# Transformer layer with gated delta rule, compressed attention and split-precision matmuls

A Trainium2 kernel in Tile, and a series of changes to it. Each change is traced through the code, then its result is given.

The kernel streams each weight unit from HBM through the sync queue into `raw` tiles, and `split` turns each quarter into a high part `wh` (ScalarE) and a low part `wl` (VectorE). The block loop keeps splits `LOOK` = 6 blocks ahead of the TensorE work, which accumulates the four quarters of most units in one PSUM tile. After a quarter that has an entry in the unit's `evac`, that generator is put in `pend` and started once `R` is done, and `step_tasks` resumes every live generator once per step, so that convolution, delta rule, attention and merge work interleaves with the weight stream. Short-lived buffers come from tagged pools with a fixed number of slots, and `tc.manual_schedule()` keeps each engine's instructions in the order of the code. Dependencies between accesses to a tile are tracked and turned into semaphore waits.

## The inputs

The reference program's inputs, by name, type and shape:

~~~text
x: float32 [1, 256, 2048]
rel_table: float32 [32, 8]
ln1_w: float32 [1, 2048]
w_in: float32 [1, 2048, 10792]
cmp_pe_k: float32 [1, 32, 128]
cmp_pe_v: float32 [1, 32, 128]
cmp_w1_k: float32 [1, 4096, 256]
cmp_w2_k: float32 [1, 256, 128]
cmp_w1_v: float32 [1, 4096, 256]
cmp_w2_v: float32 [1, 256, 128]
conv_w: float32 [1, 4, 3072]
a_log: float32 [1, 8]
dt_bias: float32 [1, 8]
gdn_norm_w: float32 [1, 128]
w_pa: float32 [1, 1024, 2048]
w_pb: float32 [1, 1024, 2048]
w_o: float32 [1, 2048, 2048]
ln2_w: float32 [1, 2048]
w_up: float32 [1, 2048, 8192]
w_down: float32 [1, 8192, 2048]
ln_f_w: float32 [2048]
~~~

## The kernel

This version passes the check below.

~~~python
import math
from contextlib import ExitStack
import numpy as np
import concourse.bass as bass
import concourse.tile as tile
from concourse import mybir
import concourse._compat as _compat
def _warn_once_fixed(msg, *args, **kwargs):
    kwargs.pop("level", None)
_compat.warn_once_per_call_stack = _warn_once_fixed
_compat.log.warn_once_per_call_stack = _warn_once_fixed
F32 = mybir.dt.float32
FR = mybir.dt.float32r
BF = mybir.dt.bfloat16
AF = mybir.ActivationFunctionType
OP = mybir.AluOpType
AX = mybir.AxisListType
T = 256
D = 2048
KD = D // 128
H = 8
HD = 128
EPS = 1e-6
NEG = -1e30
NCMP = 15
LOOK = 6
NRAW = 6
VEC_LN, VEC_CONV, VEC_NORM, VEC_ADT, VEC_PE, VEC_W2 = 0, 48, 144, 145, 161, 225
NVEC = 737
SCALE = HD ** -0.5
class Unit:
    def __init__(self, src, gemm, evac=None, cols=2048, prep=None):
        self.src, self.gemm, self.evac, self.cols, self.prep = src, gemm, evac or {}, cols, prep
def build(tc, xt, lnv, vecs, rel, onehot, win, wsm, wc, wpab, wo, wup, wdn, out):
    nc = tc.nc
    ctx = ExitStack()
    V, S, G, PE = nc.vector, nc.scalar, nc.gpsimd, nc.tensor
    cst = ctx.enter_context(tc.tile_pool(name="cst", bufs=1))
    dram = ctx.enter_context(tc.tile_pool(name="dr", bufs=1, space=bass.MemoryType.DRAM))
    stream = ctx.enter_context(tc.tile_pool(name="stream", bufs=1))
    tmp = ctx.enter_context(tc.tile_pool(name="tmp", bufs=1))
    hold = ctx.enter_context(tc.tile_pool(name="hold", bufs=1))
    psum = ctx.enter_context(tc.tile_pool(name="psum", bufs=1, space=bass.MemoryType.PSUM))
    ctx.enter_context(tc.manual_schedule())
    def sideps(name="sp"):
        return psum.tile([128, 512], F32, name=name, tag="side", bufs=4)
    def gps(name="gp"):
        return psum.tile([128, 512], F32, name=name, tag="gemm", bufs=3)
    def act(o, i, f, **kw):
        return S.activation(o, i, f, **kw)
    raws = {}
    units = []
    blocks = []
    def load(u, q, n=2):
        un = units[u]
        w = un.cols // 4
        if q % 2 == 0:
            raws[u, q // 2] = stream.tile([128, 2 * w], F32, name="raw", tag="raw", bufs=NRAW)
        o = (q % 2) * w
        nc.sync.dma_start(out=raws[u, q // 2][:, o:o + n * w], in_=un.src[:, q * w:(q + n) * w])
    whs, wls = {}, {}
    def split(b):
        u, q = blocks[b]
        w = units[u].cols // 4
        raw = raws[u, q // 2][:, (q % 2) * w:(q % 2) * w + w]
        wh = whs[b] = stream.tile([128, w], FR, name="wh", tag="wh", bufs=LOOK + 1)
        wl = wls[b] = stream.tile([128, w], FR, name="wl", tag="wl", bufs=LOOK + 1)
        act(wh, raw, AF.Copy)
        V.tensor_tensor(wl, raw, wh.bitcast(F32), op=OP.subtract)
    lnt = cst.tile([128, 3, KD], F32, name="lnt")
    nc.scalar.dma_start(out=lnt, in_=lnv)
    xT = hold.tile([128, KD, T], F32, name="xT", tag="o32")
    ln1, ln2, lnf = lnt[:, 0], lnt[:, 1], lnt[:, 2]
    xs = hold.tile([128, KD, 2 * T], FR, name="xs", tag="xs")
    vec = cst.tile([128, NVEC], F32, name="vec")
    ident = cst.tile([128, 128], F32, name="ident")
    identb = cst.tile([128, 128], BF, name="identb")
    ones = cst.tile([128, 128], F32, name="ones")
    tri = cst.tile([128, 128], F32, name="tri")
    strict = cst.tile([128, 128], F32, name="strict")
    maskneg = cst.tile([128, 128], BF, name="maskneg")
    lmask = cst.tile([128, 3, 128], F32, name="lmask")
    id16 = cst.tile([16, 16, 16], F32, name="id16")
    sel = cst.tile([60, 30], F32, name="sel")
    half = cst.tile([128, 2], F32, name="half")
    mhalf = cst.tile([128, 2], F32, name="mhalf")
    cpad = [cst.tile([128, 260], F32, name=f"cpad{i}") for i in range(3)]
    pcs = [cst.tile([128, 2, 128], F32, name=f"pc{i}") for i in range(2)]
    kall = cst.tile([128, 2, 527], F32, name="kall")
    vall = cst.tile([128, 2, 2, 2, 128], F32, name="vall")
    vcp = cst.tile([128, 2, 128], F32, name="vcp")
    tabl = cst.tile([33, 8], F32, name="tabl")
    zs = cst.tile([128, T], F32, name="zs")
    R = cst.tile([128, T], F32, name="R")
    R2 = R
    sqs = cst.tile([128, T], F32, name="sqs")
    gb = cst.tile([128, 2, 40], F32, name="gb")
    gg = cst.tile([128, 2, 8], F32, name="gg")
    eG = cst.tile([128, 8], F32, name="eG")
    neG = cst.tile([128, 8], F32, name="neG")
    eR = cst.tile([128, 8], F32, name="eR")
    tvec = dram.tile([8, 512], F32, name="tvec")
    tskew = dram.tile([128, 8, 512], F32, name="tskew")
    ldr = [dram.tile([128, 2, 128], F32, name=f"ldr{i}") for i in range(3)]
    zdr = [dram.tile([128, 2, 128], F32, name=f"zdr{i}") for i in range(3)]
    G.memset(half, 0.5)
    def consts_pool():
        G.memset(ones, 1.0)
        G.memset(zs, 0.0)
        G.memset(mhalf, -0.5)
        G.affine_select(ident, ones, pattern=[[1, 128]], compare_op=OP.is_equal, fill=0.0, base=0,
                        channel_multiplier=-1)
        G.affine_select(tri, ones, pattern=[[1, 128]], compare_op=OP.is_ge, fill=0.0, base=0,
                        channel_multiplier=-1)
        G.affine_select(strict, ones, pattern=[[-1, 128]], compare_op=OP.is_gt, fill=0.0, base=0,
                        channel_multiplier=1)
        G.affine_select(maskneg, zs[:, :128], pattern=[[1, 128]], compare_op=OP.is_ge, fill=NEG, base=0,
                        channel_multiplier=-1)
        G.affine_select(id16, ones[:16, :].rearrange("p (a b) -> p a b", a=8)[:, 0:1, :].to_broadcast([16, 16, 16]),
                        pattern=[[1, 16], [-1, 16]], compare_op=OP.is_equal, fill=0.0, base=0,
                        channel_multiplier=0)
        G.tensor_copy(identb, ident)
        G.memset(lmask, 0.0)
        for b in range(4):
            G.memset(lmask[32 * b:32 * b + 16, 0, 32 * b + 16:32 * b + 32], -1.0)
        for b in range(2):
            G.memset(lmask[64 * b:64 * b + 32, 1, 64 * b + 32:64 * b + 64], -1.0)
        G.memset(lmask[0:64, 2, 64:128], -1.0)
        for c in cpad:
            G.memset(c[:, 0:4], 0.0)
        for p in pcs:
            G.memset(p, 0.0)
        G.tensor_tensor(sel, ident[:60, 0:30], ident[:60, 30:60], op=OP.add)
    def row_stat(sq, dst, power):
        ps = sideps()
        for c in range(2):
            PE.matmul(ps[:, c * 128:(c + 1) * 128], sq[:, c * 128:(c + 1) * 128], ones, start=True, stop=True)
        col = tmp.tile([128, 2], F32, name="rc", tag="rc", bufs=2)
        V.tensor_scalar(col, ps[:, 0:256:128], 1.0 / D, EPS, op0=OP.mult, op1=OP.add)
        if power == -0.5:
            G.tensor_tensor(col, col, mhalf, op=OP.pow)
            yield
        else:
            V.reciprocal(col, col)
        dg = tmp.tile([128, 2, 128], F32, name="dg", tag="dg", bufs=1)
        for c in range(2):
            V.tensor_scalar(dg[:, c], ident, col[:, c:c + 1], None, op0=OP.mult)
        yield
        ps = sideps()
        PE.matmul(ps[:, :T], ones, dg.rearrange("p c t -> p (c t)"), start=True, stop=True)
        act(dst, ps[:, :T], AF.Copy)
    tasks = []
    def spawn(gen):
        tasks.append(gen)
    def start(gen):
        tasks.append(gen)
        advance(gen)
    def advance(g):
        try:
            next(g)
        except StopIteration:
            tasks.remove(g)
    def step_tasks():
        cnt["step"] += 1
        for g in list(tasks):
            advance(g)
    def mm3(ps, wh, wl, rhs, M, first, last):
        for j, r in enumerate(rhs):
            PE.matmul(ps[:M, :], wh[:, j * M:(j + 1) * M], r, start=(first and j == 0), stop=False)
            PE.matmul(ps[:M, :T], wl[:, j * M:(j + 1) * M], r[:, :T], start=False, stop=(last and j == 3))
    def dense(rhs, M=128, nq=4, tag=None):
        st = {}
        def gemm(q, wh, wl):
            if q % nq == 0:
                st["ps"] = gps() if tag is None else psum.tile([128, 512], F32, name="gp", tag=tag, bufs=1)
            mm3(st["ps"], wh, wl, [rhs(4 * q + j) for j in range(4)], M, q % nq == 0, q % nq == nq - 1)
            return st["ps"]
        return gemm
    def xsr(k):
        return xs[:, k, :]
    def psum_add(ps, M=128):
        a = tmp.tile([128, T], F32, name="a", tag="a", bufs=2)
        act(a[:M], ps[:M, T:2 * T], AF.Copy)
        t = tmp.tile([128, T], F32, name="t", tag="t", bufs=2)
        V.tensor_tensor(t[:M], ps[:M, :T], a[:M], op=OP.add)
        return t
    pool_a2 = tc.alloc_tile_pool(name="pa2", bufs=1)
    pool_a1 = tc.alloc_tile_pool(name="pa1", bufs=1)
    PG1 = {0: 6, .5: 8, 1: 12, 2: 6, 3: 1}
    PG2 = {0: 4, 1: 6, 1.5: 2, 2: 4, 3: 2, 4: 1}
    def page(shape, dt=F32, name="pg", kb=1):
        return pool_a1.tile(shape, dt, name=name, tag=f"g{int(2 * kb)}", bufs=PG1[kb])
    def pagea(shape, dt=F32, name="pg", kb=1):
        return pool_a2.tile(shape, dt, name=name, tag=f"a{int(2 * kb)}", bufs=PG2[kb])
    osp = {}
    th = {}
    pp = {}
    gk, gv, gz, qt, kc, vraw = {}, {}, {}, {}, {}, {}
    cnt = {"cp": 0, "pc": 0, "at": 0, "step": 0, "last": -9}
    done = set()
    def ev_gdn(h, which):
        def ev(ps):
            t = psum_add(ps)
            cp = cpad[cnt["cp"] % 3]
            cnt["cp"] += 1
            V.tensor_tensor(cp[:, 3:259], t, R, op=OP.mult)
            yield
            cw = vec[:, VEC_CONV:VEC_CONV + 96].rearrange("p (u j) -> p u j", j=4)[:, which * 8 + h, :]
            y = page([128, T], name="y")
            act(y, cp[:, 0:T], AF.Copy, scale=cw[:, 0:1])
            yield
            for j in range(1, 4):
                V.scalar_tensor_tensor(y, cp[:, j:j + T], cw[:, j:j + 1], y, op0=OP.mult, op1=OP.add)
            yield
            e = page([128, T], name="e")
            act(e, y, AF.Tanh)
            yield
            if which == 2:
                o = gv[h] = page([128, T], name="gv")
            else:
                if h not in gk:
                    gk[h] = page([128, 2, T], name="gkq", kb=2)
                o = gk[h][:, 1 - which, :]
            V.scalar_tensor_tensor(o, e, 1.0, y, op0=OP.add, op1=OP.mult)
            if which == 2:
                spawn(gdn(h))
        return ev
    def ev_z(h):
        def ev(ps):
            t = psum_add(ps)
            z = page([128, T], name="z")
            V.scalar_tensor_tensor(z, t, 0.5, R, op0=OP.mult, op1=OP.mult)
            yield
            e = page([128, T], name="ez")
            act(e, z, AF.Tanh)
            yield
            V.scalar_tensor_tensor(z, e, 1.0, z, op0=OP.add, op1=OP.mult)
            gz[h] = z
        return ev
    def ev_small(ps):
        t = psum_add(ps, 40)
        s = page([128, T], name="sm")
        V.tensor_tensor(s[:40], t[:40], R[:40], op=OP.mult)
        yield
        yield
        yield from small(s)
    def small(s):
        yield
        ps = sideps()
        for c in range(2):
            PE.transpose(ps[:, c * 40:(c + 1) * 40], s[:40, c * 128:(c + 1) * 128], ident[:40, :40])
        n = page([128, 2, 40], name="smn")
        V.tensor_copy(n.rearrange("p c k -> p (c k)"), ps[:, :80])
        act(gb, n, AF.Tanh, scale=0.5)
        V.tensor_scalar(gb, gb, 0.5, 0.5, op0=OP.mult, op1=OP.add)
        dtb = vec[:, VEC_ADT + 8:VEC_ADT + 16].rearrange("p (o h) -> p o h", o=1).to_broadcast([128, 2, 8])
        nal = page([128, 8], name="nal", kb=0)
        act(nal, vec[:, VEC_ADT:VEC_ADT + 8], AF.Exp)
        V.tensor_scalar(nal, nal, -1.0, None, op0=OP.mult)
        a = page([128, 2, 8], name="sa", kb=0)
        V.tensor_tensor(a, n[:, :, 24:32], dtb, op=OP.add)
        m = page([128, 6, 2, 8], name="sw")
        ab, e, y, dl, ln, ry = (m[:, i] for i in range(6))
        V.tensor_scalar(ab, a, 0.0, None, op0=OP.min)
        V.tensor_scalar(dl, a, 0.0, None, op0=OP.max)
        V.tensor_tensor(ab, ab, dl, op=OP.subtract)
        act(e, ab, AF.Exp)
        V.tensor_scalar(y, e, 1.0, None, op0=OP.add)
        act(ln, y, AF.Ln)
        V.reciprocal(ry, y)
        V.tensor_scalar(y, y, -1.0, None, op0=OP.add)
        V.tensor_tensor(e, e, y, op=OP.subtract)
        V.tensor_tensor(e, e, ry, op=OP.mult)
        V.tensor_tensor(ln, ln, e, op=OP.add)
        V.tensor_tensor(ln, ln, dl, op=OP.add)
        V.tensor_tensor(gg, ln, nal.rearrange("p (o h) -> p o h", o=1).to_broadcast([128, 2, 8]), op=OP.mult)
        yield
        yield
        yield
        yield
        ps = sideps()
        PE.matmul(ps[:, 0:8], tri, gg[:, 1, :], start=True, stop=True)
        PE.matmul(ps[:, 8:16], strict, gg[:, 0, :], start=True, stop=True)
        act(eG, ps[:, 0:8], AF.Exp)
        act(eR, ps[:, 8:16], AF.Exp)
        V.tensor_scalar(neG, eG, -1.0, None, op0=OP.mult)
        done.add("small")
    def gdn(h):
        while "small" not in done:
            yield
        def flat(t):
            return t.rearrange("p c t -> p (c t)")
        kq, vT = gk[h], gv[h]
        e1 = page([128, 2, 128], name="e1")
        for c in range(2):
            V.tensor_scalar(e1[:, c], strict, gg[:, c, h:h + 1], None, op0=OP.mult)
        yield
        pT = sideps("pT")
        for i in range(4):
            PE.transpose(pT[:, i * 128:(i + 1) * 128], kq[:, i // 2, (i % 2) * 128:(i % 2) * 128 + 128], ident)
        sq = page([128, 128], name="sq", kb=.5)
        ss = page([128, 16], name="ss", kb=0)
        for i in range(4):
            act(sq, pT[:, i * 128:(i + 1) * 128], AF.Square, accum_out=ss[:, i:i + 1])
        kn = page([128, 128], name="kn", kb=.5)
        V.tensor_copy(kn, pT[:, 0:128])
        yield
        V.tensor_scalar(ss[:, 4:8], ss[:, 0:4], EPS, None, op0=OP.add)
        V.reciprocal(ss[:, 10:12], ss[:, 4:6])
        V.tensor_tensor(ss[:, 10:12], ss[:, 10:12], gb[:, :, 32 + h], op=OP.mult)
        V.tensor_tensor(ss[:, 12:13], ss[:, 10:11], eR[:, h:h + 1], op=OP.mult)
        V.tensor_scalar(ss[:, 6:8], ss[:, 6:8], HD * EPS, EPS, op0=OP.mult, op1=OP.add)
        G.tensor_tensor(ss[:, 8:10], ss[:, 4:6], half, op=OP.pow)
        G.tensor_scalar(kn, kn, ss[:, 12:13], None, op0=OP.mult)
        pD = sideps("pD")
        PE.matmul(pD[:, :256], identb, maskneg.rearrange("p (o t) -> p o t", o=1).to_broadcast([128, 2, 128]),
                  start=True, stop=False)
        for c in range(2):
            PE.matmul(pD[:, c * 128:(c + 1) * 128], e1[:, c], tri, start=False, stop=(c == 1))
        dec = page([128, 2, 128], name="dec")
        act(flat(dec), pD[:, :256], AF.Exp)
        yield
        pK = sideps("pK")
        for c in range(2):
            PE.matmul(pK[:, c * 256:(c + 1) * 256], kq[:, 0, c * 128:(c + 1) * 128],
                      kq[:, :, c * 128:(c + 1) * 128], start=True, stop=True)
        lq = page([128, 2, 2, 128], name="lq", kb=2)
        for c in range(2):
            V.scalar_tensor_tensor(lq[:, c], pK[:, c * 256:(c + 1) * 256].rearrange("p (a t) -> p a t", a=2),
                                   ss[:, 10 + c:11 + c],
                                   dec[:, c:c + 1, :].to_broadcast([128, 2, 128]), op0=OP.mult, op1=OP.mult)
        ld, zd = ldr[h % 3], zdr[h % 3]
        nc.sync.dma_start(out=ld, in_=lq[:, :, 0, :])
        def diag(t, c):
            return bass.AP(tensor=t.tensor, offset=t.offset + c * 128, ap=[[16 * 256 + 16, 8], [256, 16], [1, 16]])
        fs = page([16, 3, 256], name="fs", kb=3)
        lb, tb, ft = (fs[:, i].rearrange("p (a b) -> p a b", a=16) for i in range(3))
        for c in range(2):
            nc.sync.dma_start(out=lb[c * 8:(c + 1) * 8], in_=diag(ld, c))
        yield
        pV = sideps("pV")
        for c in range(2):
            PE.transpose(pV[:, c * 128:(c + 1) * 128], vT[:, c * 128:(c + 1) * 128], ident)
        vs = page([128, 2, 128], name="vs")
        for c in range(2):
            act(vs[:, c], pV[:, c * 128:(c + 1) * 128], AF.Copy, scale=ss[:, 8 + c:9 + c])
        for _ in range(3):
            yield
        G.tensor_copy(tb, id16)
        for j in range(15):
            n, w = j + 1, 15 - j
            G.tensor_tensor(ft[:, :n, :w], tb[:, :n, j:j + 1].to_broadcast([16, n, w]),
                            lb[:, j:j + 1, j + 1:].to_broadcast([16, n, w]), op=OP.mult)
            G.tensor_tensor(tb[:, :n, j + 1:], tb[:, :n, j + 1:], ft[:, :n, :w], op=OP.subtract)
            if j % 2:
                yield
        yield
        yield
        yield
        for c in range(2):
            nc.sync.dma_start(out=diag(zd, c), in_=tb[c * 8:(c + 1) * 8])
        xt_ = page([128, 2, 128], name="xt")
        nc.sync.dma_start(out=xt_, in_=zd)
        for _ in range(6):
            yield
        lms = []
        for lev in range(3):
            lm = page([128, 2, 128], name="lm")
            G.tensor_tensor(lm, lq[:, :, 0, :], lmask[:, lev:lev + 1, :].to_broadcast([128, 2, 128]), op=OP.mult)
            lms.append(lm)
            if lev == 0:
                pX = sideps("pX")
                for c in range(2):
                    PE.transpose(pX[:, c * 128:(c + 1) * 128], xt_[:, c], ident)
                xm = page([128, 2, 128], name="xm")
                act(flat(xm), pX[:, :256], AF.Copy)
            yield
            pA = sideps("pA")
            for c in range(2):
                PE.matmul(pA[:, c * 128:(c + 1) * 128], lm[:, c], xm[:, c], start=True, stop=True)
            am = page([128, 2, 128], name="am")
            act(flat(am), pA[:, :256], AF.Copy)
            yield
            pB = sideps("pB")
            for c in range(2):
                PE.matmul(pB[:, c * 128:(c + 1) * 128], am[:, c], xt_[:, c], start=True, stop=True)
            if lev < 2:
                for c in range(2):
                    PE.matmul(pB[:, 256 + c * 128:384 + c * 128], xt_[:, c], am[:, c], start=True, stop=True)
                V.tensor_tensor(flat(xm), flat(xm), pB[:, 256:512], op=OP.add)
            V.tensor_tensor(flat(xt_), flat(xt_), pB[:, 0:256], op=OP.add)
        yield
        pv = sideps("pv0")
        PE.matmul(pv[:, :128], xt_[:, 0], vs[:, 0], start=True, stop=True)
        v0 = page([128, 128], name="v0", kb=.5)
        V.tensor_copy(v0, pv[:, :128])
        yield
        po = sideps("po0")
        PE.matmul(po[:, 0:128], kn, v0, start=True, stop=True)
        PE.matmul(po[:, 128:256], lq[:, 0, 1], v0, start=True, stop=True)
        st = page([128, 128], name="st", kb=.5)
        V.tensor_copy(st, po[:, 0:128])
        oo = page([128, 2, 128], name="oo")
        act(oo[:, 0], po[:, 128:256], AF.Copy)
        yield
        pq = sideps("pq")
        for a in range(2):
            PE.matmul(pq[:, a * 128:(a + 1) * 128], kq[:, a, 128:256], st, start=True, stop=True)
        V.scalar_tensor_tensor(vs[:, 1], pq[:, 0:128], neG[:, h:h + 1], vs[:, 1], op0=OP.mult, op1=OP.add)
        act(oo[:, 1], pq[:, 128:256], AF.Copy, scale=eG[:, h:h + 1])
        yield
        pv = sideps("pv1")
        PE.matmul(pv[:, :128], xt_[:, 1], vs[:, 1], start=True, stop=True)
        v1 = page([128, 128], name="v1", kb=.5)
        act(v1, pv[:, :128], AF.Copy)
        yield
        po = sideps("po1")
        PE.matmul(po[:, :128], lq[:, 1, 1], v1, start=True, stop=True)
        V.tensor_tensor(oo[:, 1], po[:, :128], oo[:, 1], op=OP.add)
        yield
        for c in range(2):
            act(sq, oo[:, c], AF.Square, accum_out=ss[:, c:c + 1])
        yield
        V.scalar_tensor_tensor(ss[:, 0:2], ss[:, 0:2], 1.0 / HD, ss[:, 6:8], op0=OP.mult, op1=OP.add)
        G.tensor_tensor(ss[:, 2:4], ss[:, 0:2], mhalf, op=OP.pow)
        yield
        for c in range(2):
            act(oo[:, c], oo[:, c], AF.Copy, scale=ss[:, 2 + c:3 + c])
        yield
        while h not in gz:
            yield
        pO = sideps("pO")
        for c in range(2):
            PE.transpose(pO[:, c * 128:(c + 1) * 128], oo[:, c], ident)
        ob = page([128, T], name="ob")
        V.scalar_tensor_tensor(ob, pO[:, :T], vec[:, VEC_NORM:VEC_NORM + 1], gz[h], op0=OP.mult, op1=OP.mult)
        yield
        o = osp["t"]
        act(o[:, 8 + h, :T], ob, AF.Copy)
        yield
        V.tensor_tensor(o[:, 8 + h, T:], ob, o[:, 8 + h, :T].bitcast(F32), op=OP.subtract)
        done.add(("gdn", h))
    def ev_k(g, w):
        def ev(ps):
            t = psum_add(ps)
            V.tensor_tensor(bass.AP(tensor=kall.tensor, offset=kall[:, g, w * 128:w * 128 + 1].offset,
                                    ap=[kall.ap[0], [271, 2], [1, 128]]),
                            t.rearrange("p (c k) -> p c k", c=2), R.rearrange("p (c k) -> p c k", c=2), op=OP.mult)
            done.add(("k", g, w))
            yield
        return ev
    def ev_v(g, w):
        def ev(ps):
            t = psum_add(ps)
            x = pagea([128, T], name="vx")
            V.tensor_tensor(x, t, R, op=OP.mult)
            yield
            yield
            p = sideps("pvt")
            for c in range(2):
                PE.transpose(p[:, c * 128:(c + 1) * 128], x[:, c * 128:(c + 1) * 128], ident)
            act(vall[:, g, w].rearrange("p c d -> p (c d)"), p[:, :256], AF.Copy)
            done.add(("v", g, w))
        return ev
    def ev_c(kind, g):
        def ev(ps):
            t = psum_add(ps)
            if kind not in kc:
                kc[kind] = pagea([128, 2, T], name="kc", kb=2)
            V.tensor_tensor(kc[kind][:, g], t, R, op=OP.mult)
            yield
        return ev
    cst_ = {}
    def cmp_prep(kind, u):
        def prep():
            s, r0 = divmod(8 * u, 16)
            f = pagea([128, 8, 2, NCMP], name="cf")
            src = kc[kind].rearrange("p g (n r) -> p g n r", r=16)[:, :, s:s + NCMP, r0:r0 + 8]
            pe = vec[:, VEC_PE + 32 * kind + 8 * u:VEC_PE + 32 * kind + 8 * u + 8]
            for g in range(2):
                V.tensor_tensor(f[:, :, g, :], src[:, g].rearrange("p n r -> p r n"),
                                pe.rearrange("p (r o) -> p r o", o=1).to_broadcast([128, 8, NCMP]), op=OP.add)
            yield
            sf = pagea([128, 8, 60], FR, name="sf", kb=2)
            f2 = f.rearrange("p r g n -> p r (g n)")
            act(sf[:, :, 0:30], f2, AF.Copy)
            yield
            V.tensor_tensor(sf[:, :, 30:60], f2, sf[:, :, 0:30].bitcast(F32), op=OP.subtract)
            cst_[kind, u] = sf
        return prep
    def cmp_gemm(kind, u):
        def gemm(q, wh, wl):
            if u == 0 and q == 0:
                cst_["ps"] = psum.tile([128, 512], F32, name="cps", tag="cmp", bufs=1)
            sf, ps = cst_[kind, u], cst_["ps"]
            for j in range(2):
                p = q * 2 + j
                first, last = (u == 0 and p == 0), (u == 3 and p == 7)
                PE.matmul(ps[:60, :T], sf[:, p, :], wh[:, j * T:(j + 1) * T], start=first, stop=False)
                PE.matmul(ps[:60, :T], sf[:, p, :], wl[:, j * T:(j + 1) * T], start=False, stop=last)
            return ps
        return gemm
    def ev_cmp(kind):
        def ev(ps):
            hc = pagea([60, T], name="hc")
            act(hc, ps[:60, :T], AF.Copy)
            yield
            p = sideps("pcs")
            for i in range(2):
                PE.matmul(p[:, 30 * i:30 * i + 30], hc[:, i * 128:(i + 1) * 128], sel, start=True, stop=True)
            w = pagea([128, 4, 60], name="gl")
            x, u, v, y = (w[:, i] for i in range(4))
            V.tensor_copy(x, p[:, :60])
            V.tensor_tensor(u, x, x, op=OP.mult)
            V.tensor_scalar(u, u, 0.044715, 1.0, op0=OP.mult, op1=OP.add)
            V.tensor_tensor(u, u, x, op=OP.mult)
            yield
            act(v, u, AF.Tanh, scale=math.sqrt(2.0 / math.pi))
            if kind:
                yp = pagea([128, 4, 128], name="yp", kb=2)
                G.memset(yp, 0.0)
            yield
            V.scalar_tensor_tensor(y, v, 1.0, x, op0=OP.add, op1=OP.mult)
            w2 = vec[:, VEC_W2 + 256 * kind:VEC_W2 + 256 * kind + 256].rearrange("p (i d) -> p i d", i=2)
            if kind == 0:
                V.tensor_scalar(y, y, 0.5, None, op0=OP.mult)
                yield
                p = sideps("pkc")
                for i in range(2):
                    PE.matmul(p[:, :30], w2[:, i, :], y[:, 30 * i:30 * i + 30], start=(i == 0), stop=(i == 1))
                V.tensor_copy(kall[:, :, 256:271], p[:, :30].rearrange("p (g n) -> p g n", g=2))
            else:
                V.tensor_scalar(yp[:, :, 0:NCMP], y.rearrange("p (a n) -> p a n", a=4), 0.5, None, op0=OP.mult)
                yield
                p = sideps("pvc")
                for g in range(2):
                    for i in range(2):
                        PE.matmul(p[:, g * 128:(g + 1) * 128], yp[:, 2 * i + g, :], w2[:, i, :],
                                  start=(i == 0), stop=(i == 1))
                act(vcp.rearrange("p g d -> p (g d)"), p[:, :256], AF.Copy)
            done.add(("cmp", kind))
        return ev
    def bias_table():
        G.memset(tabl[32:33, :], NEG)
        nc.sync.dma_start(out=tabl[:32, :], in_=rel)
        oh = pagea([33, 512], name="oh", kb=2)
        nc.sync.dma_start(out=oh, in_=onehot)
        yield
        yield
        p = sideps("pbt")
        PE.matmul(p[:8, :], tabl, oh, start=True, stop=True)
        tv = pagea([8, 512], name="tv", kb=2)
        V.tensor_copy(tv, p[:8, :])
        nc.sync.dma_start(out=tvec, in_=tv)
        for i in range(4):
            big = pagea([128, 2, 512], name="big", kb=4)
            nc.sync.dma_start(out=big, in_=bass.AP(tensor=tvec.tensor, offset=tvec.offset + i * 1024,
                                                   ap=[[0, 128], [512, 2], [1, 512]]))
            nc.sync.dma_start(out=tskew[:, 2 * i:2 * i + 2, :], in_=big)
            yield
        done.add("bias")
    def ev_q(h):
        def ev(ps):
            t = psum_add(ps)
            q = pagea([128, T], name="q")
            V.scalar_tensor_tensor(q, t, SCALE, R, op0=OP.mult, op1=OP.mult)
            yield
            yield from attn(h, q)
        return ev
    def attn(h, q):
        g = h // 4
        need = [("cmp", 0), ("cmp", 1), "bias", "small"] + [("k", g, w) for w in range(2)] + \
               [("v", g, w) for w in range(2)]
        while cnt["at"] >= 2 or cnt["step"] - cnt["last"] < 5 or any(n not in done for n in need):
            yield
        cnt["at"] += 1
        cnt["last"] = cnt["step"]
        tb = pagea([128, 384], name="tb", kb=1.5)
        nc.sync.dma_start(out=tb, in_=bass.AP(tensor=tskew.tensor, offset=tskew.offset + h * 512 + 127,
                                              ap=[[8 * 512 - 1, 128], [1, 384]]))
        yield
        yield
        pA, pB, pC = sideps("sA"), sideps("sB"), sideps("sC")
        PE.matmul(pA[:, :271], q[:, 0:128], kall[:, g, 0:271], start=True, stop=True)
        PE.matmul(pB[:, :271], q[:, 128:256], kall[:, g, 0:271], start=True, stop=True)
        PE.matmul(pC[:, :256], q[:, 128:256], kall[:, g, 271:527], start=True, stop=True)
        s = pagea([128, 2, 384], name="s", kb=3)
        pc = pcs[cnt["pc"] % 2]
        cnt["pc"] += 1
        for i, (p, b) in enumerate(((pA, 128), (pB, 0), (pC, 128))):
            V.tensor_tensor(s[:, :, i * 128:(i + 1) * 128], p[:, :256].rearrange("p (w k) -> p w k", w=2),
                            tb[:, b:b + 128].rearrange("p (o k) -> p o k", o=1).to_broadcast([128, 2, 128]),
                            op=OP.add)
        V.tensor_tensor(pc[:, 0, :NCMP], pA[:, 256:271], tb[:, 159:384:16], op=OP.add)
        V.tensor_tensor(pc[:, 1, :NCMP], pB[:, 256:271], tb[:, 31:256:16], op=OP.add)
        mx = pagea([128, 18], name="mx", kb=0)
        V.tensor_reduce(mx[:, 0:2], s[:, :, 0:128], axis=AX.X, op=OP.max)
        V.tensor_reduce(mx[:, 2:4], s[:, :, 128:384], axis=AX.X, op=OP.max)
        V.tensor_reduce(mx[:, 4:6], pc[:, :, :NCMP], axis=AX.X, op=OP.max)
        V.tensor_scalar(mx[:, 6:12], mx[:, 0:6], -1.0, 1e29, op0=OP.mult, op1=OP.min)
        views = [s[:, 0, 0:128], s[:, 1, 0:128], s[:, 0, 128:384], s[:, 1, 128:384], pc[:, 0, :NCMP],
                 pc[:, 1, :NCMP]]
        yield
        for i, v in enumerate(views):
            act(v, v, AF.Exp, bias=mx[:, 6 + i:7 + i], accum_out=mx[:, 12 + i:13 + i])
        yield
        yield
        yield
        V.tensor_scalar(mx[:, 12:18], mx[:, 12:18], 1e-30, None, op0=OP.max)
        V.reciprocal(mx[:, 0:6], mx[:, 12:18])
        V.tensor_tensor(mx[:, 0:4].rearrange("p (c w) -> p c w", c=2),
                        mx[:, 0:4].rearrange("p (c w) -> p c w", c=2), gb[:, :, 3 * h + 1:3 * h + 3], op=OP.mult)
        V.tensor_tensor(mx[:, 4:6], mx[:, 4:6], gb[:, :, 3 * h], op=OP.mult)
        for i, v in enumerate(views):
            V.tensor_scalar(v, v, mx[:, i:i + 1], None, op0=OP.mult)
        yield
        yield
        pt = pagea([128, 2, 512], name="pt", kb=4)
        for w in range(2):
            p = sideps("pPT")
            for i in range(3):
                PE.transpose(p[:, i * 128:(i + 1) * 128], s[:, w, i * 128:(i + 1) * 128], ident)
            PE.transpose(p[:, 384:512], pc[:, w, :], ident)
            if w:
                V.tensor_copy(pt[:, w], p)
            else:
                act(pt[:, w], p, AF.Copy)
        yield
        yield
        po = sideps("pAo")
        PE.matmul(po[:, :T], vcp[:, g], pt[:, :, 384:512], start=True, stop=False)
        for w in range(2):
            PE.matmul(po[:, :T], vall[:, g, w, 0], pt[:, w, 0:256], start=False, stop=False)
            PE.matmul(po[:, 128:T], vall[:, g, w, 1], pt[:, w, 256:384], start=False, stop=(w == 1))
        o = osp["t"]
        act(o[:, h, :T], po[:, :T], AF.Copy)
        V.tensor_tensor(o[:, h, T:], po[:, :T], o[:, h, :T].bitcast(F32), op=OP.subtract)
        done.add(("attn", h))
        cnt["at"] -= 1
    NTH = 16
    def ev_merge(br, dm):
        def ev(ps):
            t = psum_add(ps)
            V.tensor_tensor(t, t, R, op=OP.mult)
            yield
            x = th[br, dm] = pp["th"].tile([128, T], F32, name="th", tag="th", bufs=NTH)
            act(x, t, AF.Tanh, scale=0.5)
        return ev
    mt = {}
    def ev_pab(dm, hf):
        def ev(ps):
            t = psum_add(ps)
            x = th[hf, dm]
            V.scalar_tensor_tensor(x, x, 1.0, t, op0=OP.add, op1=OP.mult)
            if not hf:
                yield
            else:
                y = th[0, dm]
                V.tensor_tensor(x, x, y, op=OP.add)
                yield
                act(mt["m"][:, dm, :T], x, AF.Copy, scale=0.5)
                yield
                V.scalar_tensor_tensor(mt["m"][:, dm, T:], x, 0.5, mt["m"][:, dm, :T].bitcast(F32),
                                       op0=OP.mult, op1=OP.subtract)
        return ev
    def ev_wo(dm):
        def ev(ps):
            a = tmp.tile([128, T], F32, name="a", tag="a", bufs=2)
            act(a, ps[:, T:], AF.Copy)
            x2 = mt["x"][:, dm, :]
            V.tensor_tensor(a, a, x2, op=OP.add)
            V.tensor_tensor(x2, ps[:, :T], a, op=OP.add)
            yield
            act(mt["xs2"][:, dm, :T], x2, AF.Copy, scale=ln2[:, dm:dm + 1])
            V.scalar_tensor_tensor(mt["xs2"][:, dm, T:], x2, ln2[:, dm:dm + 1],
                                   mt["xs2"][:, dm, :T].bitcast(F32), op0=OP.mult, op1=OP.subtract)
            if dm == 0:
                G.tensor_tensor(sqs, x2, x2, op=OP.mult)
            else:
                q = tmp.tile([128, T], F32, name="q2", tag="q2", bufs=2)
                G.tensor_tensor(q, x2, x2, op=OP.mult)
                G.tensor_tensor(sqs, sqs, q, op=OP.add)
            if dm == 15:
                spawn(stat2())
        return ev
    def stat2():
        yield
        yield from row_stat(sqs, R2, -1)
    def ev_up(f):
        def ev(ps):
            t = psum_add(ps)
            V.scalar_tensor_tensor(t, t, 0.0, t, op0=OP.max, op1=OP.mult)
            yield
            hh = mt["h"][f // 16]
            act(hh[:, f % 16, :T], t, AF.Copy)
            V.tensor_tensor(hh[:, f % 16, T:], t, hh[:, f % 16, :T].bitcast(F32), op=OP.subtract)
        return ev
    def dn_units(f, dm):
        st = {}
        def gemm(j):
            def g(q, wh, wl):
                if j == 0 and q == 0:
                    st["ps"] = gps()
                mm3(st["ps"], wh, wl, [mt["h"][j][:, 4 * q + i, :] for i in range(4)], 128, j == 0 and q == 0,
                    j == 1 and q == 3)
                return st["ps"]
            return g
        u = 32 * f + 2 * dm
        return [Unit(wdn[u], gemm(0)), Unit(wdn[u + 1], gemm(1), {3: ev_dn(f, dm)})]
    def ev_dn(f, dm):
        def ev(ps):
            t = psum_add(ps)
            V.tensor_tensor(t, t, R2, op=OP.mult)
            x2 = mt["x"][:, dm, :]
            V.tensor_tensor(x2, x2, t, op=OP.add)
            yield
            if f == 1:
                if dm == 0:
                    G.tensor_tensor(sqs, x2, x2, op=OP.mult)
                else:
                    q = tmp.tile([128, T], F32, name="q2", tag="q2", bufs=2)
                    G.tensor_tensor(q, x2, x2, op=OP.mult)
                    G.tensor_tensor(sqs, sqs, q, op=OP.add)
        return ev
    WQ, WKV, WG, WZ, WM = 0, 8, 20, 44, 52
    def U(i, ev):
        return Unit(win[i], dense(xsr), {3: ev})
    def gu(h, which):
        return U(WG + which * 8 + h, ev_gdn(h, which))
    zu = [U(WZ + h, ev_z(h)) for h in range(H)]
    sm = Unit(wsm, dense(xsr, 40), {3: ev_small}, cols=640)
    kcu = [U(WKV + g, ev_c(0, g)) for g in range(2)]
    vcu = [U(WKV + 2 + g, ev_c(1, g)) for g in range(2)]
    ksu = {(g, w): U(WKV + 4 + 4 * w + g, ev_k(g, w)) for g in range(2) for w in range(2)}
    vsu = {(g, w): U(WKV + 6 + 4 * w + g, ev_v(g, w)) for g in range(2) for w in range(2)}
    qu = [U(WQ + h, ev_q(h)) for h in range(H)]
    cu = {(k, u): Unit(wc[4 * k + u], cmp_gemm(k, u), {3: ev_cmp(k)} if u == 3 else None, prep=cmp_prep(k, u))
          for k in range(2) for u in range(4)}
    mu = [[U(WM + 16 * br + dm, ev_merge(br, dm)) for br in range(2)] for dm in range(KD)]
    pu = [Unit(wpab[dm], dense(lambda k: osp["t"][:, k, :], nq=2), {1: ev_pab(dm, 0), 3: ev_pab(dm, 1)})
          for dm in range(KD)]
    g3 = [[gu(h, 1), gu(h, 0), gu(h, 2)] for h in range(H)]
    seq = []
    seq += g3[0] + [sm, kcu[0]]
    seq += g3[1] + [kcu[1], vcu[0]]
    seq += g3[2] + [vcu[1], zu[0]]
    seq += g3[3] + [ksu[0, 0], zu[1]]
    seq += g3[4] + [vsu[0, 0], zu[2]]
    seq += g3[5] + [ksu[0, 1], zu[3]]
    seq += g3[6] + [vsu[0, 1], zu[4]]
    seq += g3[7] + [ksu[1, 0], zu[5], cu[0, 0], ksu[1, 1], cu[0, 1], vsu[1, 0], cu[0, 2], vsu[1, 1], cu[0, 3], zu[6]]
    seq += [cu[1, 0], zu[7], cu[1, 1], qu[0], cu[1, 2], qu[1], cu[1, 3]] + qu[2:]
    nM = len(seq)
    NPRE = 8
    for dm in range(NPRE):
        seq += mu[dm]
    nA = len(seq)
    for dm in range(KD):
        seq.append(pu[dm])
        if dm + NPRE < KD:
            seq += mu[dm + NPRE]
    nB = len(seq)
    for dm in range(KD):
        seq.append(Unit(wo[dm], dense(lambda k: mt["m"][:, k, :]), {3: ev_wo(dm)}))
    for f in range(2):
        for t in range(32):
            seq.append(Unit(wup[32 * f + t], dense(lambda k: mt["xs2"][:, k, :]), {3: ev_up(t)}))
        for dm in range(KD):
            seq += dn_units(f, dm)
    units.extend(seq)
    NI = 3
    blocks += [(u, q) for q in range(4) for u in range(NI)]
    u = NI
    while u < len(units):
        n = 2 if units[u].prep else 1
        blocks += [(u + j, q) for q in range(4) for j in range(n)]
        u += n
    units[2].gemm = dense(xsr, tag="cmp")
    sq4 = {}
    def x_split(c):
        for k in range(4 * c, 4 * c + 4):
            act(xs[:, k, :T], xT[:, k, :], AF.Copy, scale=ln1[:, k:k + 1])
            V.scalar_tensor_tensor(xs[:, k, T:], xT[:, k, :], ln1[:, k:k + 1], xs[:, k, :T].bitcast(F32),
                                   op0=OP.mult, op1=OP.subtract)
    def x_square(c):
        x4 = xT[:, 4 * c:4 * c + 4, :]
        if c < 2:
            s2 = page([128, 2, T], name="s2", kb=2)
            s4 = pagea([128, 4, T], name="s4", kb=4)
            G.tensor_tensor(s4, x4, x4, op=OP.mult)
            G.tensor_tensor(s2, s4[:, 0:2], s4[:, 2:4], op=OP.add)
            if c == 0:
                G.tensor_tensor(sqs, s2[:, 0], s2[:, 1], op=OP.add)
            else:
                G.tensor_tensor(sqs, sqs, s2[:, 0], op=OP.add)
                G.tensor_tensor(sqs, sqs, s2[:, 1], op=OP.add)
        else:
            s4 = pagea([128, 4, T], name="s4", kb=4)
            act(s4, x4, AF.Square)
            q = page([128, T], name="q1")
            V.tensor_reduce(q, s4.rearrange("p k t -> p t k"), axis=AX.X, op=OP.add)
            V.tensor_tensor(sqs, sqs, q, op=OP.add)
    for c in range(4):
        for u in range(NI):
            load(u, c, 1)
            if u == 0:
                for k in range(4 * c, 4 * c + 4, 2 if c == 0 else 4):
                    e = k + (2 if c == 0 else 4)
                    nc.sync.dma_start(out=xT[:, k:e, :], in_=xt[:, k:e, :])
    nc.sync.dma_start(out=vec, in_=vecs)
    consts_pool()
    def split_at(b):
        if b >= len(blocks):
            return
        split(b)
        if b < 4 * NI and b % NI == 0:
            x_split(b // NI)
        if b < 4 * NI and b % NI == NI - 1:
            x_square(b // NI)
    act(eG[:, 0:2], half, AF.Tanh)
    for b in range(LOOK):
        split_at(b)
    for i in range(3):
        nc.gpsimd.dma_start(out=zdr[i].rearrange("p c t -> p (c t)"), in_=zs)
    def stat1():
        V.tensor_scalar(vec[:, VEC_CONV:VEC_CONV + 96], vec[:, VEC_CONV:VEC_CONV + 96], 0.5, None, op0=OP.mult)
        yield from row_stat(sqs, R, -0.5)
        osp["t"] = hold.tile([128, KD, 2 * T], FR, name="osp", tag="o32")
        spawn(bias_table())
        done.add("R")
    pend = []
    pool_b = None
    clock = 0.0
    loaded = 0
    halves = [(u, q) for u, q in blocks if q % 2 == 0]
    at = {x: b for b, x in enumerate(blocks)}
    lastq = [at[u, q + 1] for u, q in halves]
    halves = [x for x in halves if x[0] >= NI]
    for b, (u, q) in enumerate(blocks):
        if b == 4 * nM + 1:
            while not all(("gdn", h) in done for h in range(H)):
                print("gdn late")
                step_tasks()
            pool_a1.release()
            pp["th"] = tc.alloc_tile_pool(name="thp", bufs=1, side="right")
        if b == 4 * nA:
            while tasks:
                print("attn late")
                step_tasks()
            pool_a2.release()
            pool_b = tc.alloc_tile_pool(name="pb", bufs=1)
            mt["m"] = pool_b.tile([128, KD, 2 * T], FR, name="m", tag="m32")
        if b == 4 * nB:
            mt["xs2"] = hold.tile([128, KD, 2 * T], FR, name="xs2", tag="xs")
        if b == 4 * (nB + 16):
            mt["h"] = [hold.tile([128, KD, 2 * T], FR, name="hA", tag="o32"),
                       pool_b.tile([128, KD, 2 * T], FR, name="hB", tag="m32")]
        while loaded < len(halves) and lastq[max(0, loaded + 2 * NI - NRAW)] < b + LOOK:
            load(*halves[loaded])
            loaded += 1
        if "R" in done:
            for f, ps in pend:
                start(f(ps))
            pend = []
        if b == 4 * nB:
            pp["th"].release()
            pool_x = tc.alloc_tile_pool(name="px", bufs=1, side="right")
            mt["x"] = pool_x.tile([128, KD, T], F32, name="x2")
            for c in range(4):
                nc.gpsimd.dma_start(out=mt["x"][:, 4 * c:4 * c + 4, :], in_=xt[:, 4 * c:4 * c + 4, :])
        split_at(b + LOOK)
        if b + 10 < len(blocks):
            un = units[blocks[b + 10][0]]
            if un.prep and blocks[b + 10][1] == 0:
                spawn(un.prep())
        un = units[u]
        ps = un.gemm(q, whs.pop(b), wls.pop(b))
        if b == 4 * NI - 2:
            spawn(stat1())
        if q in un.evac:
            pend.append((un.evac[q], ps))
        clock += 0.44 if un.prep else 1.3
        if clock >= 1.2:
            clock = 0.0
            step_tasks()
    for f, ps in pend:
        start(f(ps))
    while tasks:
        step_tasks()
    for _ in row_stat(sqs, R, -0.5):
        pass
    x2 = mt["x"]
    for dm in range(KD):
        V.scalar_tensor_tensor(x2[:, dm, :], x2[:, dm, :], lnf[:, dm:dm + 1], R, op0=OP.mult, op1=OP.mult)
        if dm % 4 == 3:
            nc.sync.dma_start(out=out[:, dm - 3:dm + 1, :], in_=x2[:, dm - 3:dm + 1, :])
    pool_x.release()
    pool_b.release()
    ctx.close()
def _bucket_onehot():
    d = 255 - np.arange(512)
    n = np.maximum(d, 0)
    nf = np.maximum(n, 1).astype(np.float32)
    large = 16 + (np.log(nf / np.float32(16)) / np.float32(math.log(8)) * np.float32(16)).astype(np.int32)
    large = np.minimum(large, 31)
    b = np.where(n < 16, n, large)
    oh = np.zeros((33, 512), np.float32)
    oh[b[d >= 0], np.nonzero(d >= 0)[0]] = 1.0
    oh[32, d < 0] = 1.0
    return oh
def _units(w):
    k, n = w.shape
    return np.ascontiguousarray(w.reshape(k // 128, 128, n // 128, 128).transpose(2, 1, 0, 3)).reshape(
        n // 128, 128, k)
def _layout(inp):
    f = {k: np.asarray(v) for k, v in inp.items()}
    w_in = f["w_in"][0]
    a = {}
    a["xt"] = np.ascontiguousarray(f["x"][0].T.reshape(KD, 128, T).transpose(1, 0, 2))
    ln = np.stack([f["ln1_w"][0], f["ln2_w"][0], f["ln_f_w"]])
    a["lnv"] = np.ascontiguousarray(ln.reshape(3, KD, 128).transpose(2, 0, 1))
    v = np.zeros((128, NVEC), np.float32)
    v[:, VEC_CONV:VEC_CONV + 96] = f["conv_w"][0].reshape(4, 24, 128).transpose(2, 1, 0).reshape(128, 96)
    v[:, VEC_NORM] = f["gdn_norm_w"][0]
    v[:, VEC_ADT:VEC_ADT + 8] = f["a_log"][0][None]
    v[:, VEC_ADT + 8:VEC_ADT + 16] = f["dt_bias"][0][None]
    for i, s in enumerate("kv"):
        v[:, VEC_PE + 32 * i:VEC_PE + 32 * i + 32] = f["cmp_pe_" + s][0].T
        v[:, VEC_W2 + 256 * i:VEC_W2 + 256 * i + 256] = \
            f["cmp_w2_" + s][0].reshape(2, 128, 128).transpose(1, 0, 2).reshape(128, 256)
    a["vecs"] = v
    a["rel"] = np.ascontiguousarray(f["rel_table"])
    a["onehot"] = _bucket_onehot()
    big = np.concatenate([w_in[:, 0:2560], w_in[:, 2584:6680], w_in[:, 6696:10792]], axis=1)
    a["win"] = _units(big)
    s = np.concatenate([w_in[:, 2560:2584], w_in[:, 6680:6696]], axis=1)
    a["wsm"] = np.ascontiguousarray(s.reshape(KD, 128, 40).transpose(1, 0, 2)).reshape(128, 640)
    a["wc"] = np.concatenate([
        np.ascontiguousarray(f["cmp_w1_" + s][0].reshape(4, 8, 128, 256).transpose(0, 2, 1, 3)).reshape(4, 128, 2048)
        for s in "kv"])
    a["wpab"] = _units(np.concatenate([f["w_pa"][0], f["w_pb"][0]], axis=0))
    a["wo"] = _units(f["w_o"][0])
    a["wup"] = _units(f["w_up"][0])
    wd = _units(f["w_down"][0])
    a["wdn"] = np.ascontiguousarray(wd.reshape(KD, 128, 2, 2, 2048).transpose(2, 0, 3, 1, 4)).reshape(64, 128, 2048)
    return a
_NAMES = ["xt", "lnv", "vecs", "rel", "onehot", "win", "wsm", "wc", "wpab", "wo", "wup", "wdn"]
def kernel(**inputs):
    import concourse.bacc as _bacc
    from concourse.bass_utils import run_bass_kernel_spmd as _run
    arrays = _layout(inputs)
    nc = _bacc.Bacc("TRN2", target_bir_lowering=False, num_devices=1)
    args = [nc.dram_tensor(f"in_{n}_dram", arrays[n].shape, mybir.dt.from_np(arrays[n].dtype),
                           kind="ExternalInput").ap() for n in _NAMES]
    args.append(nc.dram_tensor("out_dram", (128, KD, T), F32, kind="ExternalOutput").ap())
    with tile.TileContext(nc) as tc:
        build(tc, *args)
    r = _run(nc, [{f"in_{n}_dram": arrays[n] for n in _NAMES}], core_ids=[0])
    got = np.asarray(r.results[0]["out_dram"])
    return np.ascontiguousarray(got.transpose(1, 0, 2).reshape(D, T).T)[None]
~~~

## The check

Each version is built for the chip and then run in the instruction-level simulator with its race detector on. The run must end, and the outputs must be finite and agree with the reference within bounds. A version can fail by a data race (a PSUM bank conflict among them), a semaphore race, a deadlock, NaN or inf, wrong values, a read of memory that it has not written, or a refusal by the build. The simulator fills memory that was never written with NaN and refuses most reads of bytes that still belong to an earlier tile. Tile gives a tile its slot at its first write; tiles of one tag take their slots in the order in which the code first writes them, while other ready work may be reordered; a deadlock over slots is found when the kernel is built.

## Change 1, to the kernel above

This one passes the check and is taken as given; a later change starts from it.

~~~diff
--- before.py
+++ after.py
@@ -24,7 +24,6 @@
 NEG = -1e30
 NCMP = 15
 LOOK = 6
-NRAW = 6
 VEC_LN, VEC_CONV, VEC_NORM, VEC_ADT, VEC_PE, VEC_W2 = 0, 48, 144, 145, 161, 225
 NVEC = 737
 SCALE = HD ** -0.5
@@ -51,18 +50,20 @@
     raws = {}
     units = []
     blocks = []
-    def load(u, q, n=2):
+    def load_unit(u, q=None):
         un = units[u]
-        w = un.cols // 4
-        if q % 2 == 0:
-            raws[u, q // 2] = stream.tile([128, 2 * w], F32, name="raw", tag="raw", bufs=NRAW)
-        o = (q % 2) * w
-        nc.sync.dma_start(out=raws[u, q // 2][:, o:o + n * w], in_=un.src[:, q * w:(q + n) * w])
+        if u not in raws:
+            raws[u] = stream.tile([128, un.cols], F32, name="raw", tag="raw", bufs=3)
+        if q is None:
+            nc.sync.dma_start(out=raws[u], in_=un.src)
+        else:
+            w = slice(q * un.cols // 4, (q + 1) * un.cols // 4)
+            nc.sync.dma_start(out=raws[u][:, w], in_=un.src[:, w])
     whs, wls = {}, {}
     def split(b):
         u, q = blocks[b]
         w = units[u].cols // 4
-        raw = raws[u, q // 2][:, (q % 2) * w:(q % 2) * w + w]
+        raw = raws[u][:, q * w:(q + 1) * w]
         wh = whs[b] = stream.tile([128, w], FR, name="wh", tag="wh", bufs=LOOK + 1)
         wl = wls[b] = stream.tile([128, w], FR, name="wl", tag="wl", bufs=LOOK + 1)
         act(wh, raw, AF.Copy)
@@ -242,7 +243,6 @@
         s = page([128, T], name="sm")
         V.tensor_tensor(s[:40], t[:40], R[:40], op=OP.mult)
         yield
-        yield
         yield from small(s)
     def small(s):
         yield
@@ -275,9 +275,6 @@
         V.tensor_tensor(ln, ln, dl, op=OP.add)
         V.tensor_tensor(gg, ln, nal.rearrange("p (o h) -> p o h", o=1).to_broadcast([128, 2, 8]), op=OP.mult)
         yield
-        yield
-        yield
-        yield
         ps = sideps()
         PE.matmul(ps[:, 0:8], tri, gg[:, 1, :], start=True, stop=True)
         PE.matmul(ps[:, 8:16], strict, gg[:, 0, :], start=True, stop=True)
@@ -293,7 +290,7 @@
         kq, vT = gk[h], gv[h]
         e1 = page([128, 2, 128], name="e1")
         for c in range(2):
-            V.tensor_scalar(e1[:, c], strict, gg[:, c, h:h + 1], None, op0=OP.mult)
+            G.tensor_scalar(e1[:, c], strict, gg[:, c, h:h + 1], None, op0=OP.mult)
         yield
         pT = sideps("pT")
         for i in range(4):
@@ -423,9 +420,9 @@
         yield
         V.scalar_tensor_tensor(ss[:, 0:2], ss[:, 0:2], 1.0 / HD, ss[:, 6:8], op0=OP.mult, op1=OP.add)
         G.tensor_tensor(ss[:, 2:4], ss[:, 0:2], mhalf, op=OP.pow)
-        yield
-        for c in range(2):
-            act(oo[:, c], oo[:, c], AF.Copy, scale=ss[:, 2 + c:3 + c])
+        for c in range(2):
+            G.tensor_scalar(oo[:, c], oo[:, c], ss[:, 2 + c:3 + c], None, op0=OP.mult)
+        yield
         yield
         while h not in gz:
             yield
@@ -802,7 +799,7 @@
             V.tensor_tensor(sqs, sqs, q, op=OP.add)
     for c in range(4):
         for u in range(NI):
-            load(u, c, 1)
+            load_unit(u, c)
             if u == 0:
                 for k in range(4 * c, 4 * c + 4, 2 if c == 0 else 4):
                     e = k + (2 if c == 0 else 4)
@@ -817,6 +814,8 @@
             x_split(b // NI)
         if b < 4 * NI and b % NI == NI - 1:
             x_square(b // NI)
+        if b == 4 * NI - 1:
+            spawn(stat1())
     act(eG[:, 0:2], half, AF.Tanh)
     for b in range(LOOK):
         split_at(b)
@@ -855,8 +854,8 @@
         if b == 4 * (nB + 16):
             mt["h"] = [hold.tile([128, KD, 2 * T], FR, name="hA", tag="o32"),
                        pool_b.tile([128, KD, 2 * T], FR, name="hB", tag="m32")]
-        while loaded < len(halves) and lastq[max(0, loaded + 2 * NI - NRAW)] < b + LOOK:
-            load(*halves[loaded])
+        while loaded < len(units) and 4 * loaded < b + LOOK + 6:
+            load_unit(loaded)
             loaded += 1
         if "R" in done:
             for f, ps in pend:
@@ -875,8 +874,6 @@
                 spawn(un.prep())
         un = units[u]
         ps = un.gemm(q, whs.pop(b), wls.pop(b))
-        if b == 4 * NI - 2:
-            spawn(stat1())
         if q in un.evac:
             pend.append((un.evac[q], ps))
         clock += 0.44 if un.prep else 1.3
~~~

## Change 2, to the kernel above

~~~diff
--- before.py
+++ after.py
@@ -817,6 +817,8 @@
             x_split(b // NI)
         if b < 4 * NI and b % NI == NI - 1:
             x_square(b // NI)
+        if b == 4 * NI - 1:
+            spawn(stat1())
     act(eG[:, 0:2], half, AF.Tanh)
     for b in range(LOOK):
         split_at(b)
~~~

The change adds a spawn of `stat1` in `split_at` when block `4 * NI - 1` is split, beside the existing spawn in the block loop. Two things are to be checked: whether the convolution weights in `vec` are scaled by 0.5 exactly once before `ev_gdn` reads them, and whether all writers and readers of `osp["t"]` use one tile.

Split 11 is emitted at `b` = 5 and spawns `stat1`; the block loop spawns it again at `b` = 10. Each run multiplies the convolution columns of `vec` by 0.5, so `ev_gdn` reads every tap but the first one of unit 0 at 0.25. That fault shows only in values, and the build comes first. `osp["t"]` is rebound at `b` = 12, before anything writes it, so one tile serves all.

The first `done.add("R")` falls at `b` = 7. Hence `ev_gdn(0, 2)` starts at `b` = 12 and spawns `gdn(0)` at 15, ahead of `ev_small` (16) in `tasks`. `small` ends at 22, after `gdn(0)` had its turn, so `gdn(0)` makes `e1` at 23, fills `lb` at 26 and issues `out=diag(zd, c)` at 40. `gdn(1)` resumes first at 36 and issues its `lb` DMA at 39.

`PG1[3]` gives `fs` one slot. The `lb` DMA of `gdn(1)` waits for the `fs` of `gdn(0)`, whose last reader, the `zd` DMA, stands behind it on the sync queue. The Trainium skill (DMA: Bandwidth & Descriptors) places such waits on the issuing sequencer. `G.tensor_copy(tb, id16)` of `gdn(1)` waits for that slot too. The circle is closed.

Verdict: it deadlocks.

Result: the version deadlocked.

~~~text
DeadlockException: Deadlock detected!
Tile fs_1099 (needed by I-1171, InstTensorCopy from kernel.py::349) is waiting for a slot of tag 'g6' of pool 'pa1' (bufs=1); all of that tag's slots are held by fs_816.
If the tiles on a line above must be live at the same time, raise bufs= for their tag or give some of them another tag.
  line 958, in kernel: with tile.TileContext(nc) as tc:
~~~

## Change 3, on top of change 1

~~~diff
--- before.py
+++ after.py
@@ -24,6 +24,7 @@
 NEG = -1e30
 NCMP = 15
 LOOK = 6
+NRAW = 6
 VEC_LN, VEC_CONV, VEC_NORM, VEC_ADT, VEC_PE, VEC_W2 = 0, 48, 144, 145, 161, 225
 NVEC = 737
 SCALE = HD ** -0.5
@@ -830,11 +831,7 @@
     pend = []
     pool_b = None
     clock = 0.0
-    loaded = 0
-    halves = [(u, q) for u, q in blocks if q % 2 == 0]
-    at = {x: b for b, x in enumerate(blocks)}
-    lastq = [at[u, q + 1] for u, q in halves]
-    halves = [x for x in halves if x[0] >= NI]
+    loaded = NI
     for b, (u, q) in enumerate(blocks):
         if b == 4 * nM + 1:
             while not all(("gdn", h) in done for h in range(H)):
~~~

The change starts the block loop's `loaded` at `NI` instead of 0, deletes the `halves`, `at` and `lastq` lists, and defines `NRAW` again. Two things are to be checked: whether the quarter loads before the loop fill all of `raws` for units 0 to `NI - 1`, and whether `load_unit(NI)` can get its `raw` slot once the splits of unit 0 have read it.

The loop over `c` and `u` calls `load_unit(u, c)` twelve times. The first call for a unit makes a `[128, un.cols]` tile, and each call copies `slice(q * un.cols // 4, (q + 1) * un.cols // 4)`, 512 columns; four calls cover all 2048. `split` reads `raws[u][:, q * w:(q + 1) * w]` with `w` = 512, the same ranges. With `loaded = NI` the block loop begins at unit 3, so these quarter copies are the only source for blocks 0 to 11, and they are complete.

`4 * loaded < b + LOOK + 6` first admits unit 3 at `b` = 1. Its tile is the fourth on three slots and waits for `raws[0]`, read by splits 0, 3, 6 and 9. Split 9 is emitted at `b` = 3 and takes the `wh` slot freed by gemm 2. Gemms 0 to 2 need splits 0 to 2 and the first `xs` chunk, whose DMAs precede this load on the sync queue. No task exists before `b` = 5, so no DMA behind the load is needed.

Nothing else reads `halves`, `at` or `lastq`, and unit u is loaded at `b` = 4u-11, before its first split at `b` = 4u-6, or 4u-9 for the second unit of an interleaved pair.

Verdict: it passes the check.

Result: the version passed the check.

## Change 4, to the kernel above

~~~diff
--- before.py
+++ after.py
@@ -55,7 +55,7 @@
         un = units[u]
         w = un.cols // 4
         if q % 2 == 0:
-            raws[u, q // 2] = stream.tile([128, 2 * w], F32, name="raw", tag="raw", bufs=NRAW)
+            raws[u, q // 2] = stream.tile([128, 2 * w], F32, name="raw", tag="raw", bufs=6)
         o = (q % 2) * w
         nc.sync.dma_start(out=raws[u, q // 2][:, o:o + n * w], in_=un.src[:, q * w:(q + n) * w])
     whs, wls = {}, {}
@@ -242,7 +242,6 @@
         s = page([128, T], name="sm")
         V.tensor_tensor(s[:40], t[:40], R[:40], op=OP.mult)
         yield
-        yield
         yield from small(s)
     def small(s):
         yield
@@ -275,9 +274,6 @@
         V.tensor_tensor(ln, ln, dl, op=OP.add)
         V.tensor_tensor(gg, ln, nal.rearrange("p (o h) -> p o h", o=1).to_broadcast([128, 2, 8]), op=OP.mult)
         yield
-        yield
-        yield
-        yield
         ps = sideps()
         PE.matmul(ps[:, 0:8], tri, gg[:, 1, :], start=True, stop=True)
         PE.matmul(ps[:, 8:16], strict, gg[:, 0, :], start=True, stop=True)
@@ -293,7 +289,7 @@
         kq, vT = gk[h], gv[h]
         e1 = page([128, 2, 128], name="e1")
         for c in range(2):
-            V.tensor_scalar(e1[:, c], strict, gg[:, c, h:h + 1], None, op0=OP.mult)
+            G.tensor_scalar(e1[:, c], strict, gg[:, c, h:h + 1], None, op0=OP.mult)
         yield
         pT = sideps("pT")
         for i in range(4):
@@ -423,9 +419,9 @@
         yield
         V.scalar_tensor_tensor(ss[:, 0:2], ss[:, 0:2], 1.0 / HD, ss[:, 6:8], op0=OP.mult, op1=OP.add)
         G.tensor_tensor(ss[:, 2:4], ss[:, 0:2], mhalf, op=OP.pow)
-        yield
-        for c in range(2):
-            act(oo[:, c], oo[:, c], AF.Copy, scale=ss[:, 2 + c:3 + c])
+        for c in range(2):
+            G.tensor_scalar(oo[:, c], oo[:, c], ss[:, 2 + c:3 + c], None, op0=OP.mult)
+        yield
         yield
         while h not in gz:
             yield
~~~

The change writes the `raw` buffer count as a literal 6, removes four yields around `small`, and moves the `e1` and `oo` scalings in `gdn` to GpSimd. Two things are to be checked: whether the shifted tasks still find free `page` and `side` slots without a cyclic wait, and whether the GpSimd scalings read finished `gg` and `ss` values and complete before TensorE reads their results.

`ev_small` starts at `b` = 16, and with the shorter yield chain `done.add("small")` falls at `b` = 18. It precedes `gdn(0)` in `tasks`, so `gdn(0)` makes `e1` in that step, first writes `fs` at 21 and issues the `zd` DMA that reads it last at 35. `gdn(1)` writes its `fs` at 39, and later heads follow 20 blocks apart against a hold of 14 steps. The other heads keep their blocks; `gdn(0)` takes its pages four steps sooner, when the pages of `small` and the `y` and `e` of head 0 are free again, and frees none of them later. Every `sideps` tile has its writer and last reader in one resumption, so its slot never waits across a yield. The literal 6 equals `NRAW`.

VectorE writes `gg` before `done.add("small")`, and `e1` is written after it; the tracked dependency makes GpSimd wait, and makes the `pD` matmuls wait for `e1`. `ss[:, 2:4]` comes from the `pow` just above the `oo` scaling. Both run on GpSimd, and the tracked dependency makes the scaling wait for the `pow`. All operands are in SBUF. The `pO` transposes read `oo` under a tracked dependency, two yields on.

Verdict: it passes the check.

Result: the version passed the check.

## Change 5, on top of change 4

~~~diff
--- before.py
+++ after.py
@@ -24,7 +24,7 @@
 NEG = -1e30
 NCMP = 15
 LOOK = 6
-NRAW = 6
+AHEAD = 20
 VEC_LN, VEC_CONV, VEC_NORM, VEC_ADT, VEC_PE, VEC_W2 = 0, 48, 144, 145, 161, 225
 NVEC = 737
 SCALE = HD ** -0.5
@@ -828,10 +828,7 @@
     pool_b = None
     clock = 0.0
     loaded = 0
-    halves = [(u, q) for u, q in blocks if q % 2 == 0]
-    at = {x: b for b, x in enumerate(blocks)}
-    lastq = [at[u, q + 1] for u, q in halves]
-    halves = [x for x in halves if x[0] >= NI]
+    halves = [(b, u, q) for b, (u, q) in enumerate(blocks) if q % 2 == 0 and u >= NI]
     for b, (u, q) in enumerate(blocks):
         if b == 4 * nM + 1:
             while not all(("gdn", h) in done for h in range(H)):
@@ -851,8 +848,8 @@
         if b == 4 * (nB + 16):
             mt["h"] = [hold.tile([128, KD, 2 * T], FR, name="hA", tag="o32"),
                        pool_b.tile([128, KD, 2 * T], FR, name="hB", tag="m32")]
-        while loaded < len(halves) and lastq[max(0, loaded + 2 * NI - NRAW)] < b + LOOK:
-            load(*halves[loaded])
+        while loaded < len(halves) and halves[loaded][0] < b + AHEAD:
+            load(*halves[loaded][1:])
             loaded += 1
         if "R" in done:
             for f, ps in pend:
~~~

The change replaces the `lastq` test on issuing `load` with a fixed distance, issuing each half whose first block lies below `b + AHEAD`, with `AHEAD` 20. Two things are to be checked: whether each `raw` slot's old tile gets all its `split` reads before the new load overwrites it, and whether no work those splits wait for needs a sync-queue DMA placed behind that load.

From B = 24 on and outside interleaved pairs, a half with first block B is now loaded at `b` = B-19. Its slot's old tile starts at block B-12, and that tile's last split, B-11, is emitted at `b` = B-17, two iterations later. The DMA waits for the release, so nothing is overwritten early, but it holds up the sync queue meanwhile: the Trainium skill (DMA: Bandwidth & Descriptors) puts the wait on the issuing sequencer.

At `b` = 35 the half of block 54 is loaded. All six `raw` slots belong to the halves of blocks 42 to 53, and the oldest needs splits 42 and 43, emitted at `b` = 36 and 37. Later in iteration 35 `gdn(0)` issues its `zd` DMAs and the DMA that first writes `xt_`, all behind that load.

Next in the same step `ev_gdn(1, 2)` first writes `gv[1]` on VectorE. `xt_` and `gv[1]` share tag `g2`, whose tiles are first written in code order, so this write waits for the `xt_` DMA. The subtraction of split 42 stands behind it on VectorE. The load waits for the split, the split for `gv[1]`, `gv[1]` for `xt_`, and `xt_` for the load.

Verdict: it deadlocks.

Result: the version deadlocked.

~~~text
DeadlockException: Deadlock detected!
Tile raw_958 (needed by I-959, InstDMACopy from kernel.py::60) is waiting for a slot of tag 'raw' (without tag= or offset=, a tile's tag is its name) of pool 'stream' (bufs=6); all of that tag's slots are held by raw_729, raw_763, raw_803, raw_847, raw_886, raw_927.
If the tiles on a line above must be live at the same time, raise bufs= for their tag or give some of them another tag.
  line 949, in kernel: with tile.TileContext(nc) as tc:
~~~
